# A change to a kernel

A Trainium2 kernel in Tile. Each change is traced through the code before it is run; then its result is given, and at the end why.

## The inputs

From the reference program:

~~~python
D_MODEL = 1024
BATCH = 1
SEQ = 1024
DEPTH = 1
MIX_WIDTH = D_MODEL
DIFF_WIDTH = MIX_WIDTH // 2
RET_WIDTH = MIX_WIDTH - DIFF_WIDTH
N_DIFF_HEADS = 4
DIFF_HEAD_DIM = DIFF_WIDTH // N_DIFF_HEADS // 2
DIFF_V_DIM = 2 * DIFF_HEAD_DIM
N_RET_HEADS = 4
RET_HEAD_DIM = RET_WIDTH // N_RET_HEADS
D_FF = 4 * D_MODEL
Q_BLOCK = 128
RET_CHUNK = 128
NORM_EPS = 1e-5
IN_WIDTH = 3 * DIFF_WIDTH + 4 * RET_WIDTH
kernel_name = "hybrid_diffattn_retention_block"
_first_inputs = setup_inputs
_narrow_inputs = setup_inputs
_drawn_inputs = setup_inputs
def setup_inputs(seed: int = 0) -> dict:
    key = jax.random.key(seed)
    ks = jax.random.split(key, 16)
    f32 = jnp.float32
    def nrm(k, shape, scale):
        return jax.random.normal(k, shape, f32) * scale
    return {
        "x": nrm(ks[0], (BATCH, SEQ, D_MODEL), 1.0),
        "norm1_g": 1.0 + nrm(ks[1], (DEPTH, D_MODEL), 0.02),
        "w_in": nrm(ks[2], (DEPTH, D_MODEL, IN_WIDTH), D_MODEL ** -0.5),
        "lambda_q1": nrm(ks[3], (DEPTH, DIFF_HEAD_DIM), 0.1),
        "lambda_k1": nrm(ks[4], (DEPTH, DIFF_HEAD_DIM), 0.1),
        "lambda_q2": nrm(ks[5], (DEPTH, DIFF_HEAD_DIM), 0.1),
        "lambda_k2": nrm(ks[6], (DEPTH, DIFF_HEAD_DIM), 0.1),
        "diff_norm_g": 1.0 + nrm(ks[7], (DEPTH, DIFF_V_DIM), 0.02),
        "ret_norm_g": 1.0 + nrm(ks[8], (DEPTH, RET_WIDTH), 0.02),
        "w_out": nrm(ks[9], (DEPTH, MIX_WIDTH, D_MODEL), MIX_WIDTH ** -0.5),
        "norm2_g": 1.0 + nrm(ks[10], (DEPTH, D_MODEL), 0.02),
        "w_up": nrm(ks[11], (DEPTH, D_MODEL, D_FF), D_MODEL ** -0.5),
        "w_down": nrm(ks[12], (DEPTH, D_FF, D_MODEL), D_FF ** -0.5),
        "final_norm_g": 1.0 + nrm(ks[13], (D_MODEL,), 0.02),
    }
def setup_inputs(seed=0):
    import zlib
    import numpy as np
    out = dict(_first_inputs(seed))
    spreads = {}
    factors = {'lambda_q1': 4.024,
     'lambda_k1': 2.917,
     'lambda_q2': 8.0,
     'diff_norm_g': 5.299,
     'ret_norm_g': 7.959,
     'norm2_g': 3.582,
     'final_norm_g': 2.733}
    for name, (base, spread) in spreads.items():
        noise = np.random.default_rng([zlib.crc32(name.encode()), seed]).standard_normal(out[name].shape)
        drawn = base * np.exp(spread * noise) if base else spread * noise
        out[name] = __import__('jax').numpy.asarray(drawn.astype(out[name].dtype))
    for name, factor in factors.items():
        out[name] = (out[name] * factor).astype(out[name].dtype)
    return out
def setup_inputs(seed=0):
    out = dict(_narrow_inputs(seed))
    wider = {'lambda_q2': 12.0, 'diff_norm_g': 3.99, 'ret_norm_g': 4.05, 'final_norm_g': 3.07}
    for name, times in wider.items():
        mean = out[name].mean()
        out[name] = (mean + times * (out[name] - mean)).astype(out[name].dtype)
    return out
def setup_inputs(seed=0):
    import zlib
    import numpy as np
    out = dict(_drawn_inputs(seed))
    spreads = {}
    factors = {'lambda_q2': 8.0}
    for name, (base, spread) in spreads.items():
        noise = np.random.default_rng([zlib.crc32(name.encode()), seed]).standard_normal(out[name].shape)
        drawn = base * np.exp(spread * noise) if base else spread * noise
        out[name] = __import__('jax').numpy.asarray(drawn.astype(out[name].dtype))
    for name, factor in factors.items():
        out[name] = (out[name] * factor).astype(out[name].dtype)
    return out
~~~

## The kernel

This version passes the check below.

~~~python
import math
from contextlib import ExitStack
import numpy as np
import concourse.bass as bass
import concourse.tile as tile
from concourse import mybir
from concourse._compat import with_exitstack
F32 = mybir.dt.float32
F32R = mybir.dt.float32r
AF = mybir.ActivationFunctionType
ALU = mybir.AluOpType
P = 128
S = 1024
D = 1024
NB = S // P
KC = D // P
DFF = 4096
NFU = DFF // P
NH = 4
EPS = 1e-5
LAMBDA_INIT = 0.8 - 0.6 * math.exp(-0.3 * 0)
MASKED = -1.0e30
WARM = 10
SLOTS = {"x": 16, "raw": 5, "pair": 12, "m": 5, "p": 4, "tab": 2}
@with_exitstack
def hybrid_block_kernel(
    ctx: ExitStack,
    tc: tile.TileContext,
    xT: bass.AP,
    x: bass.AP,
    w_in: bass.AP,
    w_out: bass.AP,
    w_up: bass.AP,
    w_down: bass.AP,
    gains: bass.AP,
    gf: bass.AP,
    lam_vecs: bass.AP,
    consts: bass.AP,
    decay: bass.AP,
    out: bass.AP,
):
    nc = tc.nc
    PSUM = bass.MemoryType.PSUM
    const = ctx.enter_context(tc.tile_pool(name="const", bufs=1))
    small = ctx.enter_context(tc.tile_pool(name="small", bufs=3))
    wst = ctx.enter_context(tc.tile_pool(name="wst", bufs=1))
    big = ctx.enter_context(tc.tile_pool(name="big", bufs=1))
    psU = ctx.enter_context(tc.tile_pool(name="psU", bufs=2, space=PSUM))
    psS = ctx.enter_context(tc.tile_pool(name="psS", bufs=2, space=PSUM))
    psT = ctx.enter_context(tc.tile_pool(name="psT", bufs=2, space=PSUM))
    def f(t):
        return t.bitcast(F32)
    def slot(tag, name, shape=(P, 1024), dt=F32):
        return big.tile(list(shape), dt, tag=tag, name=name, bufs=SLOTS[tag])
    def tiny(name, n=1):
        return small.tile([P, n], F32, name=name, tag=f"t{n}", bufs=12 if n < 4 else 6)
    def bank(name):
        return psU.tile([P, 512], F32, tag="u", name=name)
    def banks(name):
        return psS.tile([P, S], F32, tag="s", name=name)
    def tbank(name):
        return psT.tile([P, 512], F32, tag="t", name=name)
    def half(i):
        return slice(i * 512, i * 512 + 512)
    def blk(i):
        return slice(i * P, i * P + P)
    def split(hi, lo, src, lo_eng=None):
        nc.scalar.activation(hi, src, AF.Copy)
        (lo_eng or nc.vector).tensor_tensor(lo, src, f(hi), op=ALU.subtract)
    def weight_tiles(name, pool=None):
        raw = wst.tile([P, 1024], F32, tag="wraw", name=f"{name}_raw", bufs=2)
        if pool is None:
            hi = wst.tile([P, 1024], F32R, tag="whi", name=f"{name}_hi", bufs=2)
            lo = wst.tile([P, 1024], F32R, tag="wlo", name=f"{name}_lo", bufs=2)
        else:
            hi, lo = (slot(pool[i], f"{name}_{i}", dt=F32R) for i in range(2))
        return raw, hi, lo
    def weight(src, name, pool=None):
        raw, hi, lo = weight_tiles(name, pool)
        dst = raw if len(src.shape) == 2 else raw.rearrange("p (a b) -> p a b", a=src.shape[1])
        nc.sync.dma_start(dst, src)
        split(hi, lo, raw, nc.gpsimd)
        return hi, lo
    def rsqrt_mean(dst, ssum, n, tmp):
        nc.vector.tensor_scalar(tmp, ssum, 1.0 / n, EPS, op0=ALU.mult, op1=ALU.add)
        nc.gpsimd.tensor_tensor(dst, tmp, nhalf[:, : dst.shape[-1]], op=ALU.pow)
    gains_sb = const.tile([P, 24], F32, name="gains_sb")
    nc.sync.dma_start(gains_sb, gains)
    g1 = gains_sb[:, 0:8]
    dng = const.tile([P, 1], F32, name="dng")
    nc.vector.tensor_scalar(dng, gains_sb[:, 8:9], 1.0 - LAMBDA_INIT, None, op0=ALU.mult)
    rng = gains_sb[:, 9:13]
    g2c = gains_sb[:, 13:21]
    ident = const.tile([P, P], F32, name="ident")
    maskM = const.tile([P, P], F32, name="maskM")
    ones = const.tile([P, P], F32, name="ones")
    nc.gpsimd.memset(ones, 1.0)
    nhalf = const.tile([P, NB], F32, name="nhalf")
    nc.gpsimd.memset(nhalf, -0.5)
    warm = tbank("warm")
    for i in range(WARM):
        nc.tensor.matmul(warm[:, blk(0)], ones, ones, start=True, stop=True)
    xg_hi = [slot("x", f"xg_hi{c}", dt=F32R) for c in range(KC)]
    xg_lo = [slot("x", f"xg_lo{c}", dt=F32R) for c in range(KC)]
    x_raw = [slot("pair", f"xTraw{c}") for c in range(KC)]
    w_units = {u: weight_tiles(f"w_in{u}") for u in (0, 4)}
    def load_x(c, lo_=0, n=S):
        cs = slice(lo_, lo_ + n)
        raw, hi, lo = x_raw[c][:, cs], xg_hi[c][:, cs], xg_lo[c][:, cs]
        nc.sync.dma_start(raw, xT[blk(c), cs])
        nc.scalar.activation(hi, raw, AF.Copy, scale=g1[:, c : c + 1])
        nc.vector.scalar_tensor_tensor(
            lo, raw, g1[:, c : c + 1], f(hi), op0=ALU.mult, op1=ALU.subtract
        )
    def load_w(u, i):
        ws_ = slice(i * 256, i * 256 + 256)
        raw, hi, lo = (t[:, ws_] for t in w_units[u])
        nc.sync.dma_start(raw, w_in[u, :, ws_])
        split(hi, lo, raw, nc.gpsimd)
    load_w(0, 0)
    load_x(0, 0, 512)
    load_w(4, 0)
    load_x(0, 512, 512)
    load_x(1)
    for i in range(1, 4):
        load_w(0, i)
        load_w(4, i)
        load_x(2 * i)
        load_x(2 * i + 1)
    w_units = {u: w_units[u][1:] for u in w_units}
    nc.sync.dma_start(ident, consts[:, 1152:1280])
    ss1 = const.tile([P, NB], F32, name="ss1")
    rstd1 = const.tile([P, NB], F32, name="rstd1")
    rstdB = slot("tab", "rstdB")
    for hf in range(2):
        for b in range(hf * 4, hf * 4 + 4):
            xb = slot("pair", f"xb{b}")
            nc.sync.dma_start(xb, x[blk(b), :])
            nc.scalar.activation(xb, xb, AF.Square, accum_out=ss1[:, b : b + 1])
        if hf == 0:
            w_units[8] = weight(w_in[8], "w_in8", ("p", "p"))
        ts = slice(hf * 4, hf * 4 + 4)
        rsqrt_mean(rstd1[:, ts], ss1[:, ts], D, tiny("ms", 4))
        diag = slot("pair", f"diag{hf}", (P, 4, P))
        for i in range(4):
            b = hf * 4 + i
            nc.vector.tensor_scalar(diag[:, i, :], ident, rstd1[:, b : b + 1], None, op0=ALU.mult)
        pb = tbank(f"rstdB_ps{hf}")
        nc.tensor.matmul(pb, ones, diag.rearrange("p a b -> p (a b)"), start=True, stop=True)
        nc.scalar.activation(rstdB[:, half(hf)], pb, AF.Copy)
    tabD = slot("tab", "tabD")
    nc.sync.dma_start(tabD, consts[:, 0:1024])
    nc.sync.dma_start(maskM, consts[:, 1024:1152])
    lv = slot("p", "lv", (P, 4, 64))
    nc.sync.dma_start(lv, lam_vecs.partition_broadcast(P))
    ld = const.tile([P, 2], F32, name="ld")
    lj = slot("p", "lj", (P, 64))
    for i in range(2):
        nc.vector.tensor_tensor_reduce(
            lj, lv[:, 2 * i, :], lv[:, 2 * i + 1, :], 1.0, 0.0, ALU.mult, ALU.add, ld[:, i : i + 1]
        )
    le = const.tile([P, 2], F32, name="le")
    nc.scalar.activation(le, ld, AF.Exp)
    neglam = const.tile([P, 1], F32, name="neglam")
    nc.vector.tensor_tensor(neglam, le[:, 1:2], le[:, 0:1], op=ALU.subtract)
    nc.vector.tensor_scalar(neglam, neglam, -LAMBDA_INIT, None, op0=ALU.add)
    def proj_matmuls(ps, w, hf, c):
        whi, wlo = w
        for a, r, first, last in (
            (whi, xg_hi, c == 0, False),
            (whi, xg_lo, False, False),
            (wlo, xg_hi, False, c == KC - 1),
        ):
            nc.tensor.matmul(ps, a[:, blk(c)], r[c][:, half(hf)], start=first, stop=last)
    def evacuate(dst, ps, tab, scale):
        if scale is None:
            nc.vector.tensor_tensor(dst, ps, tab, op=ALU.mult)
        else:
            nc.vector.scalar_tensor_tensor(dst, ps, scale, tab, op0=ALU.mult, op1=ALU.mult)
    def unit(u, dst, key, row=None, scale=None):
        w = weight(w_in[u], f"w_in{u}")
        t = slot("raw", f"proj{u}")
        tab = rstdB
        if row is not None:
            tab = t
            nc.sync.dma_start(t, decay[row : row + 1, :].partition_broadcast(P))
            nc.vector.tensor_tensor(t, t, rstdB, op=ALU.mult)
        for hf in range(2):
            ps = bank(f"pj{u}_{hf}")
            for c in range(KC):
                proj_matmuls(ps, w, hf, c)
                if c % 2 and c < KC - 1:
                    yield
            evacuate(t[:, half(hf)], ps, tab[:, half(hf)], scale)
            if hf == 1:
                dst[key] = t
            yield
    def q_scale(h):
        return 2.0 ** (8.0 * (h + 1) / NH) / 8.0
    raws = [dict() for _ in range(2 * NH)]
    def projections():
        for h in range(1, NH):
            yield from unit(h, raws[h], "q", scale=q_scale(h))
            yield from unit(4 + h, raws[h], "k")
            yield from unit(8 + h, raws[h], "v")
        for h in range(NH):
            d = raws[NH + h]
            yield from unit(16 + h, d, "k", row=4 + h)
            yield from unit(12 + h, d, "q", row=h)
            yield from unit(20 + h, d, "v")
            yield from unit(24 + h, d, "g")
    def pair(src, name):
        hi, lo = slot("pair", f"{name}_hi", dt=F32R), slot("pair", f"{name}_lo", dt=F32R)
        split(hi, lo, src)
        return hi, lo
    def to_tokens(src, hi_of, lo_of, name):
        for g in range(2):
            pt = tbank(f"{name}_tr{g}")
            for i in range(4):
                nc.tensor.transpose(pt[:, blk(i)], src[:, blk(g * 4 + i)], ident)
            p4 = pt.rearrange("p (a b) -> p a b", a=4)
            nc.scalar.activation(hi_of(g), p4, AF.Copy)
            nc.vector.tensor_tensor(lo_of(g), p4, f(hi_of(g)), op=ALU.subtract)
    def values(src, name):
        vs = [slot("pair", f"{name}_{g}", (P, 4, 2, P), F32R) for g in range(2)]
        to_tokens(src, lambda g: vs[g][:, :, 0, :], lambda g: vs[g][:, :, 1, :], name)
        return lambda j: vs[j // 4][:, j % 4, :, :].rearrange("p a b -> p (a b)")
    def attention(h, mix):
        slope = 2.0 ** (-8.0 * (h + 1) / NH)
        d = raws[h]
        lower, upper = slice(0, 64), slice(64, 128)
        qt, kt = d.pop("q"), d.pop("k")
        qs = [slot("pair", f"q{h}_{m}", dt=F32R) for m in range(2)]
        ks = [slot("pair", f"k{h}_{m}", dt=F32R) for m in range(2)]
        klo = slot("pair", f"klo{h}", dt=F32R)
        for m, (own, other) in enumerate(((lower, upper), (upper, lower))):
            nc.scalar.activation(qs[m][own, :], qt[own, :], AF.Copy)
            nc.vector.tensor_tensor(
                qs[m][other, :], qt[own, :], f(qs[m][own, :]), op=ALU.subtract
            )
            nc.scalar.activation(ks[m][own, :], kt[own, :], AF.Copy)
            nc.vector.tensor_copy(ks[m][other, :], f(ks[m][own, :]))
            nc.vector.tensor_tensor(klo[own, :], kt[own, :], f(ks[m][own, :]), op=ALU.subtract)
        v = values(d.pop("v"), f"v{h}")
        o = slot("m", f"ao{h}", (P, NB, P))
        ss = tiny("ass", NB)
        rstd = tiny("arstd", NB)
        def scores(t):
            L = (t + 1) * P
            mx, sm = tiny("mx", 2), tiny("sm", 2)
            pm = []
            pss = [banks(f"sc{h}_{t}_{m}") for m in range(2)]
            for lo_ in range(0, L, 512):
                hs = slice(lo_, min(L, lo_ + 512))
                for m in range(2):
                    nc.tensor.matmul(
                        pss[m][:, hs], qs[m][:, blk(t)], ks[m][:, hs], start=True, stop=False
                    )
                for m, ms in enumerate((lower, upper)):
                    nc.tensor.matmul(
                        pss[m][:, hs], qs[m][ms, blk(t)], klo[ms, hs], start=False, stop=True
                    )
            for m in range(2):
                ps = pss[m]
                sb = slot("p", f"p{h}_{t}_{m}")
                nc.vector.tensor_tensor_reduce(
                    sb[:, :L], ps[:, :L], tabD[:, S - L : S], 1.0, -3.0e38,
                    ALU.add, ALU.max, mx[:, m : m + 1],
                )
                nm = tiny("nm")
                nc.vector.tensor_scalar(nm, mx[:, m : m + 1], -slope, None, op0=ALU.mult)
                nc.scalar.activation(
                    sb[:, :L], sb[:, :L], AF.Exp, bias=nm, scale=slope, accum_out=sm[:, m : m + 1]
                )
                pm.append(sb)
            rs = tiny("rs", 2)
            nc.vector.reciprocal(rs, sm)
            cc = tiny("cc")
            nc.vector.tensor_scalar(
                cc, rs[:, 1:2], sm[:, 0:1], neglam, op0=ALU.mult, op1=ALU.mult
            )
            nc.vector.scalar_tensor_tensor(
                pm[0][:, :L], pm[1][:, :L], cc, pm[0][:, :L], op0=ALU.mult, op1=ALU.add
            )
            return pm[0], rs
        def to_keys(t, A):
            parts = []
            for g0 in range(0, t + 1, 4):
                n = min(4, t + 1 - g0)
                pt = tbank(f"at{h}_{t}_{g0}")
                for i in range(n):
                    nc.tensor.transpose(pt[:, blk(i)], A[:, blk(g0 + i)], ident)
                a2 = slot("pair", f"a{h}_{t}_{g0}", (P, 2, 512), F32R)
                ahi, alo = a2[:, 0, : n * P], a2[:, 1, : n * P]
                nc.scalar.activation(ahi, pt[:, : n * P], AF.Copy)
                nc.vector.tensor_tensor(alo, pt[:, : n * P], f(ahi), op=ALU.subtract)
                parts += [(ahi[:, blk(i)], alo[:, blk(i)]) for i in range(n)]
            return parts
        def weighted(t, parts, rs):
            po = tbank(f"av{h}_{t}")
            for j, (ahi, alo) in enumerate(parts):
                nc.tensor.matmul(po[:, :256], ahi, v(j), start=(j == 0), stop=False)
                nc.tensor.matmul(po[:, :256], alo, v(j), start=False, stop=(j == t))
            o1 = small.tile([P, P], F32, name="o1", tag="o", bufs=2)
            nc.scalar.activation(o1, po[:, P:256], AF.Copy, scale=rs[:, 0:1])
            nc.vector.scalar_tensor_tensor(
                o[:, t, :], po[:, 0:P], rs[:, 0:1], o1, op0=ALU.mult, op1=ALU.add
            )
            oj = small.tile([P, P], F32, name="oj", tag="oj", bufs=1)
            nc.scalar.activation(oj, o[:, t, :], AF.Square, accum_out=ss[:, t : t + 1])
        def finish(g):
            gs = slice(g * 4, g * 4 + 4)
            rsqrt_mean(rstd[:, gs], ss[:, gs], P, tiny("ams", 4))
            pt = tbank(f"amt{h}_{g}")
            for i in range(4):
                t = g * 4 + i
                nc.scalar.activation(o[:, t, :], o[:, t, :], AF.Copy, scale=rstd[:, t : t + 1])
                nc.tensor.transpose(pt[:, blk(i)], o[:, t, :], ident)
            nc.scalar.activation(mix[:, half(g)], pt, AF.Copy, scale=dng)
        yield 3
        ahead = scores(0)
        yield 2
        for n in range(len(late)):
            late.pop(0)()
        for t in range(NB):
            A, rs = ahead
            if t + 1 < NB:
                ahead = scores(t + 1)
            parts = to_keys(t, A)
            yield 1.4
            weighted(t, parts, rs)
            if t == 5:
                finish(0)
            yield 1.2
        late.append(lambda: finish(1))
    def retention(h, mix):
        d = raws[NH + h]
        kt = d.pop("k")
        khi, klo = pair(kt, f"k_r{h}")
        qt = d.pop("q")
        qs = [slot("pair", f"q_r{h}_{g}", (P, 4, 2, P), F32R) for g in range(2)]
        for g in range(2):
            q4 = qt[:, half(g)].rearrange("p (a b) -> p a b", a=4)
            split(qs[g][:, :, 0, :], qs[g][:, :, 1, :], q4)
        kd = [slot("pair", f"kd{h}_{i}", (P, NB, P), F32R) for i in range(2)]
        to_tokens(
            kt,
            lambda g: kd[0][:, g * 4 : g * 4 + 4, :],
            lambda g: kd[1][:, g * 4 : g * 4 + 4, :],
            f"kd{h}",
        )
        yield 1.5
        v = values(d.pop("v"), f"v_r{h}")
        yield 2
        gt = d.pop("g")
        sg = slot("tab", f"sg{h}")
        nc.scalar.activation(sg, gt, AF.Sigmoid)
        nc.vector.tensor_tensor(gt, gt, sg, op=ALU.mult)
        o = slot("m", f"ro{h}", (P, NB, P))
        ss = tiny("rss", NB)
        rstd = tiny("rrstd", NB)
        pst = banks(f"state{h}")
        def steps():
            st = None
            step = 0
            for g in range(2):
                ps = banks(f"rs{h}_{g}")
                for i in range(4):
                    c = g * 4 + i
                    q2 = qs[g][:, i, :, :].rearrange("p a b -> p (a b)")
                    o2 = i * 256
                    nc.tensor.matmul(
                        ps[:, o2 : o2 + 256], khi[:, blk(c)], q2, start=(i % 2 == 0), stop=False,
                        skip_group_check=True,
                    )
                    nc.tensor.matmul(
                        ps[:, o2 : o2 + P], klo[:, blk(c)], q2[:, :P], start=False, stop=True,
                        skip_group_check=True,
                    )
                p4 = ps.rearrange("p (a t b) -> p a t b", a=4, t=2)
                w = slot("tab", f"rw{h}_{g}", (P, 4, P))
                nc.scalar.activation(w, p4[:, :, 1, :], AF.Copy)
                nc.vector.tensor_tensor(w, p4[:, :, 0, :], w, op=ALU.add)
                nc.vector.tensor_tensor(
                    w, w, maskM.unsqueeze(1).to_broadcast([P, 4, P]), op=ALU.mult
                )
                a2 = slot("pair", f"ra{h}_{g}", (P, 2, 512), F32R)
                ahi, alo = a2[:, 0, :], a2[:, 1, :]
                split(ahi, alo, w.rearrange("p a b -> p (a b)"))
                yield step
                step += 1
                for i in range(4):
                    c = g * 4 + i
                    po = tbank(f"rp{h}_{c}")[:, :256]
                    if c:
                        for a in range(2):
                            nc.tensor.matmul(po, qs[g][:, i, a, :], st, start=(a == 0), stop=False)
                    nc.tensor.matmul(po, ahi[:, blk(i)], v(c), start=(c == 0), stop=False)
                    nc.tensor.matmul(po, alo[:, blk(i)], v(c), start=False, stop=True)
                    if c < NB - 1:
                        for a in range(2):
                            nc.tensor.matmul(
                                pst[:, :256], kd[a][:, c, :], v(c),
                                start=(c == 0 and a == 0), stop=(a == 1), skip_group_check=True,
                            )
                        s1 = small.tile([P, P], F32, name="s1", tag="s1", bufs=1)
                        nc.scalar.activation(s1, pst[:, P:256], AF.Copy)
                        nc.vector.tensor_tensor(s1, pst[:, :P], s1, op=ALU.add)
                        st = small.tile([P, 256], F32R, name="st", bufs=2, tag="st")
                        split(st[:, :P], st[:, P:], s1)
                    o1 = small.tile([P, P], F32, name="o1", tag="o", bufs=2)
                    nc.scalar.activation(o1, po[:, P:256], AF.Copy)
                    nc.vector.tensor_tensor(o[:, c, :], po[:, 0:P], o1, op=ALU.add)
                    oj = small.tile([P, P], F32, name="oj", tag="oj", bufs=1)
                    nc.scalar.activation(oj, o[:, c, :], AF.Square, accum_out=ss[:, c : c + 1])
                    yield step
                    step += 1
        def finish(g):
            gs = slice(g * 4, g * 4 + 4)
            rsqrt_mean(rstd[:, gs], ss[:, gs], P, tiny("rms", 4))
            pt2 = tbank(f"rmt{h}_{g}")
            for i in range(4):
                c = g * 4 + i
                nc.scalar.activation(o[:, c, :], o[:, c, :], AF.Copy, scale=rstd[:, c : c + 1])
                nc.tensor.transpose(pt2[:, blk(i)], o[:, c, :], ident)
            nc.vector.scalar_tensor_tensor(
                mix[:, half(g)], pt2, rng[:, h : h + 1], gt[:, half(g)], op0=ALU.mult, op1=ALU.mult
            )
        for step in steps():
            yield 3 if step in (0, 5) else 2.25
            if step == 0:
                for n in range(len(late)):
                    late.pop(0)()
            if step == 6:
                finish(0)
        if h < NH - 1:
            late.append(lambda: finish(1))
        else:
            finish(1)
    mixes = {}
    mix_parts = {}
    x1 = {}
    def out_pass(th, ch):
        two = banks(f"op{th}{ch}")
        ps = [two[:, half(0)], two[:, half(1)], bank(f"op{th}{ch}_2"), bank(f"op{th}{ch}_3")]
        for hd in range(2 * NH):
            if hd % 2 == 0:
                src = w_out[hd * P : hd * P + 256, half(ch)].rearrange("(i p) c -> p i c", p=P)
                whi, wlo = weight(src, f"w_out{th}{ch}{hd}")
            if ch == 0:
                m2 = slot("x", f"mx{hd}_{th}", (P, 2, 512), F32R)
                split(m2[:, 0, :], m2[:, 1, :], mixes[hd][:, half(th)])
                mix_parts[hd, th] = (m2[:, 0, :], m2[:, 1, :])
            mhi, mlo = mix_parts[hd, th]
            ws_ = half(hd % 2)
            for b in range(4):
                for m, r, first, last in (
                    (mhi, whi, hd == 0, False),
                    (mlo, whi, False, False),
                    (mhi, wlo, False, hd == 2 * NH - 1),
                ):
                    nc.tensor.matmul(ps[b], m[:, blk(b)], r[:, ws_], start=first, stop=last)
            yield
        for b in range(4):
            xb = x1[th * 4 + b][:, half(ch)]
            nc.vector.tensor_tensor(xb, ps[b], xb, op=ALU.add)
    ps0 = {}
    for hf in range(2):
        ps0[8, hf] = bank(f"pj8_{hf}")
    for u in (0, 4):
        t = banks(f"pj{u}")
        ps0[u, 0], ps0[u, 1] = t[:, half(0)], t[:, half(1)]
    for c in range(KC):
        for u in (0, 4):
            for hf in range(2):
                proj_matmuls(ps0[u, hf], w_units[u], hf, c)
    for u, key, scale in ((0, "q", q_scale(0)), (4, "k", None)):
        t = slot("raw", f"proj{u}")
        for hf in range(2):
            evacuate(t[:, half(hf)], ps0[u, hf], rstdB[:, half(hf)], scale)
        raws[0][key] = t
    t = slot("raw", "proj8")
    for hf in range(2):
        for c in range(KC):
            proj_matmuls(ps0[8, hf], w_units[8], hf, c)
        evacuate(t[:, half(hf)], ps0[8, hf], rstdB[:, half(hf)], None)
    raws[0]["v"] = t
    filler = projections()
    def fill(n=1):
        for _ in range(n):
            next(filler, None)
    def need(h, keys):
        while not all(k in raws[h] for k in keys):
            next(filler)
    late = []
    owed = 8
    def run(chain, rate=1):
        nonlocal owed
        for eighths in chain:
            owed += eighths * rate
            if owed >= 1:
                fill(int(owed))
                owed -= int(owed)
    for h in range(NH):
        need(h, "qkv")
        mixes[h] = slot("m", f"mix{h}")
        run(attention(h, mixes[h]))
    for h in range(NH):
        need(NH + h, "qkvg")
        mixes[NH + h] = slot("p", f"mix{NH + h}")
        if h == NH - 1:
            fill(100)
            filler = out_pass(0, 0)
            owed = 0.5
            run(retention(h, mixes[NH + h]), 0.25)
        else:
            run(retention(h, mixes[NH + h]))
    for b in range(NB):
        x1[b] = slot("raw" if b < 4 else "pair", f"x1_{b}")
        nc.sync.dma_start(x1[b], x[blk(b), :])
    fill(100)
    hh, hl = {}, {}
    ss2 = const.tile([P, NB], F32, name="ss2")
    r2 = const.tile([P, NB], F32, name="r2")
    def second_norm(th):
        for c in range(KC):
            if c % 2 == 0:
                hi2 = slot("x", f"hh{th}{c}", (P, 2, 512), F32R)
                lo2 = slot("x", f"hl{th}{c}", (P, 2, 512), F32R)
            hi, lo = hi2[:, c % 2, :], lo2[:, c % 2, :]
            pt = tbank(f"hT{th}_{c}")
            for i in range(4):
                nc.tensor.transpose(pt[:, blk(i)], x1[th * 4 + i][:, blk(c)], ident)
            nc.scalar.activation(hi, pt, AF.Copy, scale=g2c[:, c : c + 1])
            nc.vector.scalar_tensor_tensor(
                lo, pt, g2c[:, c : c + 1], f(hi), op0=ALU.mult, op1=ALU.subtract
            )
            hh[th, c], hl[th, c] = hi, lo
            yield
        for b in range(th * 4, th * 4 + 4):
            junk = slot("pair", f"sq2_{b}")
            nc.scalar.activation(junk, x1[b], AF.Square, accum_out=ss2[:, b : b + 1])
        ts = slice(th * 4, th * 4 + 4)
        nc.vector.tensor_scalar(r2[:, ts], ss2[:, ts], 1.0 / D, EPS, op0=ALU.mult, op1=ALU.add)
        nc.vector.reciprocal(r2[:, ts], r2[:, ts])
        yield
    w_ups, ups, ws = {}, {}, {}
    def up(u, hf):
        if hf == 0:
            ups[u] = slot("m", f"up_hi{u}", dt=F32R), slot("p", f"up_lo{u}", dt=F32R)
        whi, wlo = w_ups[u]
        ps = bank(f"up{u}_{hf}")
        for c in range(KC):
            hi, lo = hh[hf, c], hl[hf, c]
            for a, r, first, last in (
                (whi, hi, c == 0, False),
                (whi, lo, False, False),
                (wlo, hi, False, c == KC - 1),
            ):
                nc.tensor.matmul(ps, a[:, blk(c)], r, start=first, stop=last)
        t = slot("pair", f"relu{u}_{hf}", (P, 512))
        nc.scalar.activation(t, ps, AF.Relu)
        nc.scalar.activation(t, t, AF.Square)
        split(ups[u][0][:, half(hf)], ups[u][1][:, half(hf)], t)
    def down_matmuls(ps, us, b, hf):
        hs = half(hf)
        for k, u in enumerate(us):
            (uhi, ulo), (whi, wlo) = ups[u], ws[u]
            for a, r, first, stop in (
                (uhi, whi, k == 0, False),
                (ulo, whi, False, False),
                (uhi, wlo, False, k == len(us) - 1),
            ):
                nc.tensor.matmul(ps, a[:, blk(b)], r[:, hs], start=first, stop=stop)
    def down(us, b):
        ps = banks(f"dn{us[0]}_{b}")
        for hf in range(2):
            down_matmuls(ps[:, half(hf)], us, b, hf)
        nc.vector.scalar_tensor_tensor(
            x1[b], ps, r2[:, b : b + 1], x1[b], op0=ALU.mult, op1=ALU.add
        )
    def last_down(us, b):
        halves = [half(0), half(1)] if b == NB - 1 else [slice(0, D)]
        ssum = tiny("sf", 2)
        junk = slot("pair", f"sqf{b}")
        if len(halves) == 1:
            down(us, b)
        for hf, hs in enumerate(halves):
            if len(halves) == 2:
                ps = bank(f"dl{b}_{hf}")
                down_matmuls(ps, us, b, hf)
                nc.vector.scalar_tensor_tensor(
                    x1[b][:, hs], ps, r2[:, b : b + 1], x1[b][:, hs], op0=ALU.mult, op1=ALU.add
                )
            nc.scalar.activation(
                junk[:, hs], x1[b][:, hs], AF.Square, accum_out=ssum[:, hf : hf + 1]
            )
        mf, rf = tiny("mf"), tiny("rf")
        if len(halves) == 2:
            nc.vector.tensor_tensor(ssum[:, 0:1], ssum[:, 0:1], ssum[:, 1:2], op=ALU.add)
        rsqrt_mean(rf, ssum[:, 0:1], D, mf)
        y = slot("m", f"y{b}")
        for hs in halves:
            nc.vector.scalar_tensor_tensor(
                y[:, hs], x1[b][:, hs], rf, gfB[:, hs], op0=ALU.mult, op1=ALU.mult
            )
            nc.sync.dma_start(out[blk(b), hs], y[:, hs])
    def load_up(u):
        if u < NFU:
            w_ups[u] = weight(w_up[u], f"w_up{u}")
    def load_down(u):
        if u < NFU:
            ws[u] = weight(w_down[blk(u), :], f"w_dn{u}", ("pair", "tab" if u % 2 else "pair"))
    for _ in out_pass(0, 1):
        pass
    filler = second_norm(0)
    for ch in range(2):
        for n, _ in enumerate(out_pass(1, ch)):
            fill(n % 2)
    fill()
    load_up(0)
    load_up(1)
    filler = second_norm(1)
    up(0, 0)
    fill(2)
    up(1, 0)
    fill(100)
    load_down(0)
    load_down(1)
    up(0, 1)
    up(1, 1)
    load_up(2)
    gfB = slot("raw", "gfB")
    nc.sync.dma_start(gfB, gf.partition_broadcast(P))
    for c in range(1, NFU // 2 + 1):
        us = (2 * c - 2, 2 * c - 1)
        for b in range(NB):
            (down if c < NFU // 2 else last_down)(us, b)
            if b == 0:
                load_up(2 * c + 1)
            elif b == 2:
                load_down(2 * c)
            elif b == 4:
                load_down(2 * c + 1)
            elif b == 6:
                load_up(2 * c + 2)
            if b % 2 == 1 and c < NFU // 2:
                up(2 * c + b // 4, b // 2 % 2)
def _constants():
    i = np.arange(P)[:, None]
    c = np.arange(S)[None, :]
    dist = (c - (S - P) - i).astype(np.float64)
    tabD = np.where(dist <= 0, dist, MASKED)
    mask = (np.arange(P)[:, None] <= np.arange(P)[None, :]).astype(np.float64)
    consts = np.concatenate([tabD, mask, np.eye(P)], axis=1).astype(np.float32)
    log_g = np.log1p(-np.exp2(-5.0 - np.arange(NH, dtype=np.float64)))[:, None]
    pos = np.arange(S, dtype=np.float64)[None, :]
    decay = np.concatenate(
        [np.exp(log_g * pos), np.exp(-log_g * pos) * P**-0.5], axis=0
    ).astype(np.float32)
    return consts, decay
def _arrays(inputs):
    a = {k: np.asarray(v) for k, v in inputs.items()}
    x = a["x"][0]
    w_in = a["w_in"][0]
    nu = w_in.shape[1] // P
    def units(w):
        n = w.shape[1] // P
        return w.reshape(KC, P, n, P).transpose(2, 1, 0, 3).reshape(n, P, D)
    gains = np.zeros((P, 24), np.float32)
    gains[:, 0:8] = a["norm1_g"][0].reshape(KC, P).T
    gains[:, 8] = a["diff_norm_g"][0]
    gains[:, 9:13] = a["ret_norm_g"][0].reshape(NH, P).T
    gains[:, 13:21] = a["norm2_g"][0].reshape(KC, P).T
    consts, decay = _constants()
    lam = np.stack([a[f"lambda_{n}"][0] for n in ("q1", "k1", "q2", "k2")])
    arrays = {
        "xT": x.T,
        "x": x,
        "w_in": units(w_in),
        "w_out": a["w_out"][0],
        "w_up": units(a["w_up"][0]),
        "w_down": a["w_down"][0],
        "gains": gains,
        "gf": a["final_norm_g"],
        "lam_vecs": lam,
        "consts": consts,
        "decay": decay,
    }
    return {k: np.ascontiguousarray(v) for k, v in arrays.items()}
def kernel(**inputs):
    import concourse.bacc as bacc
    from concourse.bass_utils import run_bass_kernel_spmd
    arrays = _arrays(inputs)
    nc = bacc.Bacc("TRN2", target_bir_lowering=False, num_devices=1)
    args = {
        k: nc.dram_tensor(f"in_{k}", v.shape, mybir.dt.from_np(v.dtype), kind="ExternalInput").ap()
        for k, v in arrays.items()
    }
    out = nc.dram_tensor("out_y", (S, D), F32, kind="ExternalOutput").ap()
    with tile.TileContext(nc) as tc:
        hybrid_block_kernel(tc, **args, out=out)
    r = run_bass_kernel_spmd(nc, [{f"in_{k}": v for k, v in arrays.items()}], core_ids=[0])
    return r.results[0]["out_y"].reshape(1, S, D)
~~~

## The check

Each version is built for the chip and then run in the instruction-level simulator with its race detector on. The run must end, and the outputs must be finite and agree with the reference within bounds. A version can fail by a data race, a semaphore race, a deadlock, NaN or inf, wrong values, a read of memory that it has not written, or a refusal by the build. The simulator fills memory that was never written with NaN and refuses most reads of bytes that still belong to an earlier tile. Tile gives a tile its slot at its first write; tiles of one tag take their slots in the order in which the code first writes them, while other ready work may be reordered; a deadlock over slots is found when the kernel is built. The race detector takes semaphore waits and drains, with what follows from them, as order. Queue order serves between TensorE's matmuls and transposes, except in the row-tile case below; on another engine it does not order a compute instruction's write after an earlier compute instruction's read, whatever the distance. It also counts as data races, when nothing orders them, two engines on one PSUM bank and 32-partition quadrant, reads included; two matmuls from different row tiles of one tiling mode into one bank and quadrant; and two Pool instructions in which different Q7 cores both read or both write the same 16 partitions, the cores being counted from each operand's start partition. A wait on an engine's compute instruction covers its earlier compute instructions. Most reads of SBUF or PSUM bytes last written under another tensor's name are refused, padding included.

## Change 1, to the kernel above

~~~diff
--- before.py
+++ after.py
@@ -43,6 +43,7 @@
     PSUM = bass.MemoryType.PSUM
     const = ctx.enter_context(tc.tile_pool(name="const", bufs=1))
     small = ctx.enter_context(tc.tile_pool(name="small", bufs=3))
+    dram = ctx.enter_context(tc.tile_pool(name="dram", bufs=1, space=bass.MemoryType.DRAM))
     wst = ctx.enter_context(tc.tile_pool(name="wst", bufs=1))
     big = ctx.enter_context(tc.tile_pool(name="big", bufs=1))
     psU = ctx.enter_context(tc.tile_pool(name="psU", bufs=2, space=PSUM))
@@ -519,133 +520,292 @@
         x1[b] = slot("raw" if b < 4 else "pair", f"x1_{b}")
         nc.sync.dma_start(x1[b], x[blk(b), :])
     fill(100)
-    hh, hl = {}, {}
-    ss2 = const.tile([P, NB], F32, name="ss2")
+    ss2 = const.tile([P, 2, NB], F32, name="ss2")
     r2 = const.tile([P, NB], F32, name="r2")
+    x1_dram = [dram.tile([P, D], F32, name=f"x1d{b}", tag=f"x1d{b}", bufs=1) for b in range(NB)]
+    hf32, hops = {}, {}
+    def squares(th, ch):
+        for b in range(th * 4, th * 4 + 4):
+            junk = slot("tab", f"sq2_{b}_{ch}", (P, 512))
+            nc.scalar.activation(
+                junk, x1[b][:, half(ch)], AF.Square, accum_out=ss2[:, ch, b : b + 1]
+            )
+    def h_operand(name, src2, tag):
+        hi = slot(tag, f"h{name}_hi", (P, 2, 512), F32R)
+        lo = slot(tag, f"h{name}_lo", (P, 2, 512), F32R)
+        split(hi, lo, src2)
+        return hi, lo
     def second_norm(th):
-        for c in range(KC):
-            if c % 2 == 0:
-                hi2 = slot("x", f"hh{th}{c}", (P, 2, 512), F32R)
-                lo2 = slot("x", f"hl{th}{c}", (P, 2, 512), F32R)
-            hi, lo = hi2[:, c % 2, :], lo2[:, c % 2, :]
-            pt = tbank(f"hT{th}_{c}")
-            for i in range(4):
-                nc.tensor.transpose(pt[:, blk(i)], x1[th * 4 + i][:, blk(c)], ident)
-            nc.scalar.activation(hi, pt, AF.Copy, scale=g2c[:, c : c + 1])
+        ts = slice(th * 4, th * 4 + 4)
+        nc.vector.tensor_tensor(ss2[:, 0, ts], ss2[:, 0, ts], ss2[:, 1, ts], op=ALU.add)
+        rsqrt_mean(r2[:, ts], ss2[:, 0, ts], D, tiny("n2", 4))
+        xn = []
+        for b in range(th * 4, th * 4 + 4):
+            t = slot("pair", f"xn{b}")
+            nc.vector.tensor_scalar(t, x1[b], r2[:, b : b + 1], None, op0=ALU.mult)
+            nc.sync.dma_start(x1_dram[b], x1[b])
+            xn.append(t)
+        yield
+        for kk in range(2):
+            for cp in range(2):
+                tag = ("m" if kk == 0 else "p") if th else "tab" if kk and cp else "pair"
+                t2 = slot(tag, f"hf{th}{kk}{cp}", (P, 2, 512))
+                for i in range(2):
+                    c = kk * 4 + cp * 2 + i
+                    pt = tbank(f"hT{th}_{c}")
+                    for j in range(4):
+                        nc.tensor.transpose(pt[:, blk(j)], xn[j][:, blk(c)], ident)
+                    nc.scalar.activation(t2[:, i, :], pt, AF.Copy, scale=g2c[:, c : c + 1])
+                hf32[kk, th, cp] = t2
+                if th == 0 or kk == 1:
+                    hops[f"B{kk + 1}{th + 1}", cp] = h_operand(f"B{kk + 1}{th + 1}_{cp}", t2, "x")
+                yield
+    def h_sums(cp):
+        b11, b21 = hf32[0, 0, cp], hf32[1, 0, cp]
+        b12, b22 = hf32[0, 1, cp], hf32[1, 1, cp]
+        sub = ALU.subtract
+        nc.vector.tensor_tensor(b11, b12, b11, op=sub)
+        hops["T1", cp] = h_operand(f"T1_{cp}", b11, "pair")
+        nc.vector.tensor_tensor(b12, b22, b12, op=sub)
+        nc.vector.tensor_tensor(b22, b22, b11, op=sub)
+        hops["T2", cp] = h_operand(f"T2_{cp}", b22, "x")
+        hops["T3", cp] = h_operand(f"T3_{cp}", b12, "pair")
+        nc.vector.tensor_tensor(b21, b21, b22, op=sub)
+        hops["T4", cp] = h_operand(f"T4_{cp}", b21, "pair")
+    NP = NFU // 2
+    U_KEYS = ("A11", "S1", "S2", "S4", "S3", "A12", "A22")
+    u_dram = {
+        (k, g): dram.tile([P, 2, 512], F32, name=f"ud_{k}_{g}", tag=f"ud_{k}_{g}", bufs=1)
+        for k in U_KEYS
+        for g in range(NP // 2)
+    }
+    def w_ops(p):
+        ra, rb = (slot("raw", f"wu{2 * p + i}") for i in range(2))
+        nc.sync.dma_start(ra, w_up[2 * p])
+        nc.sync.dma_start(rb, w_up[2 * p + 1])
+        ops = {}
+        hi, lo = (wst.tile([P, 1024], F32R, tag=f"w{n}", name=f"aa_{n}{p}", bufs=2) for n in ("hi", "lo"))
+        split(hi, lo, ra)
+        ops["A11"], ops["A12"] = (hi[:, half(0)], lo[:, half(0)]), (hi[:, half(1)], lo[:, half(1)])
+        yield ops
+        sb = slot("tab", f"ws{p}")
+        tt = nc.vector.tensor_tensor
+        s1, s2 = sb[:, half(1)], sb[:, half(0)]
+        tt(s1, rb[:, half(0)], rb[:, half(1)], op=ALU.add)
+        tt(s2, s1, ra[:, half(0)], op=ALU.subtract)
+        hi, lo = (wst.tile([P, 1024], F32R, tag=f"w{n}", name=f"ss_{n}{p}", bufs=2) for n in ("hi", "lo"))
+        split(hi, lo, sb)
+        ops["S2"], ops["S1"] = (hi[:, half(0)], lo[:, half(0)]), (hi[:, half(1)], lo[:, half(1)])
+        yield
+        tt(rb[:, half(0)], ra[:, half(0)], rb[:, half(0)], op=ALU.subtract)
+        s3 = slot("m", f"s3_{p}", (P, 2, 512), F32R)
+        split(s3[:, 0, :], s3[:, 1, :], rb[:, half(0)])
+        ops["S3"] = s3[:, 0, :], s3[:, 1, :]
+        hi, lo = (wst.tile([P, 1024], F32R, tag="wraw", name=f"as_{n}{p}", bufs=2) for n in ("hi", "lo"))
+        split(hi[:, half(0)], lo[:, half(0)], rb[:, half(1)])
+        ops["A22"] = hi[:, half(0)], lo[:, half(0)]
+        yield
+        tt(ra[:, half(1)], ra[:, half(1)], s2, op=ALU.subtract)
+        split(hi[:, half(1)], lo[:, half(1)], ra[:, half(1)])
+        ops["S4"] = hi[:, half(1)], lo[:, half(1)]
+        yield
+    def up_product(ps, a, bname, first=True, last=True):
+        ahi, alo = a
+        for c in range(4):
+            bhi, blo = (t[:, c % 2, :] for t in hops[bname, c // 2])
+            for l, r, f_, s_ in (
+                (ahi, bhi, c == 0, False),
+                (ahi, blo, False, False),
+                (alo, bhi, False, c == 3),
+            ):
+                nc.tensor.matmul(
+                    ps, l[:, blk(c)], r, start=first and f_, stop=s_, skip_group_check=True
+                )
+    up_state = {}
+    def up_head(p):
+        gen = w_ops(p)
+        ops = next(gen)
+        X = bank(f"upX{p}")
+        YW = banks(f"upYW{p}")
+        Y, W = YW[:, half(0)], YW[:, half(1)]
+        up_product(X, ops["A11"], "B11")
+        sc = slot("m" if p == 1 else "raw", f"s{p}", (P, 2, 512))
+        nc.scalar.activation(sc[:, 0, :], X, AF.Copy)
+        up_product(Y, ops["A12"], "B21")
+        ca = slot("p", f"ca{p}")
+        nc.vector.tensor_tensor(ca[:, half(0)], Y, sc[:, 0, :], op=ALU.add)
+        up_state[p] = gen, ops, X, W, sc, ca
+    def up_middle(p):
+        gen, ops, X, W, sc, ca = up_state[p]
+        next(gen)
+        up_product(X, ops["S2"], "T2", first=False)
+        nc.scalar.activation(sc[:, 1, :], X, AF.Copy)
+        up_product(W, ops["S1"], "T1")
+        next(gen)
+        up_product(X, ops["S3"], "T3", first=False)
+        nc.scalar.activation(sc[:, 0, :], X, AF.Copy)
+        nc.vector.tensor_tensor(ca[:, half(1)], W, sc[:, 0, :], op=ALU.add)
+        next(gen)
+    def store(key, p, src):
+        nc.sync.dma_start(u_dram[key, p // 2][:, p % 2, :], src)
+    def relu2(t):
+        nc.scalar.activation(t, t, AF.Relu)
+        nc.scalar.activation(t, t, AF.Square)
+    def up_tail(p):
+        gen, ops, X, W, sc, ca = up_state.pop(p)
+        Z = tbank(f"upZ{p}")
+        up_product(Z, ops["A22"], "T4")
+        cb = slot("m", f"cb{p}")
+        nc.vector.tensor_tensor(cb[:, half(0)], Z, sc[:, 0, :], op=ALU.add)
+        up_product(W, ops["S4"], "B22", first=False)
+        nc.vector.tensor_tensor(cb[:, half(1)], W, sc[:, 1, :], op=ALU.add)
+        relu2(ca)
+        store("A11", p, ca[:, half(0)])
+        store("A22", p, ca[:, half(1)])
+        relu2(cb)
+        store("A12", p, cb[:, half(0)])
+        tt = nc.vector.tensor_tensor
+        a11, a22, a12, a21 = ca[:, half(0)], ca[:, half(1)], cb[:, half(0)], cb[:, half(1)]
+        sa = slot("m", f"sa{p}")
+        sb = slot("p", f"sb{p}")
+        s1, s2, s4 = sa[:, half(0)], sa[:, half(1)], sb[:, half(0)]
+        tt(s1, a21, a22, op=ALU.add)
+        store("S1", p, s1)
+        tt(s2, s1, a11, op=ALU.subtract)
+        store("S2", p, s2)
+        tt(s4, a12, s2, op=ALU.subtract)
+        store("S4", p, s4)
+        tt(sb[:, half(1)], a11, a21, op=ALU.subtract)
+        store("S3", p, sb[:, half(1)])
+    t12 = {}
+    def down_right(key, g):
+        def load(k, n):
+            t = slot("raw", f"dw{key}{g}{k}{n}", (P, 2, 512))
+            nc.sync.dma_start(t, w_down[k, n, g].rearrange("p (a b) -> p a b", a=2))
+            return t
+        sub = ALU.subtract
+        tt = nc.vector.tensor_tensor
+        if key == "B11":
+            return load(0, 0)
+        if key == "T1":
+            b12, b11 = load(0, 1), load(0, 0)
+            t12[g] = t = slot("pair", f"t1_{g}", (P, 2, 512))
+            tt(t, b12, b11, op=sub)
+            return t
+        if key == "T2":
+            b22, t = load(1, 1), t12[g]
+            tt(t, b22, t, op=sub)
+            return t
+        if key == "B22":
+            return load(1, 1)
+        if key == "T3":
+            b22, b12 = load(1, 1), load(0, 1)
+            tt(b12, b22, b12, op=sub)
+            return b12
+        if key == "B21":
+            return load(1, 0)
+        b21 = load(1, 0)
+        tt(b21, b21, t12[g], op=sub)
+        return b21
+    def down_ops(akey, bkey, g):
+        a = slot("raw", f"da{akey}{g}", (P, 2, 512))
+        nc.sync.dma_start(a, u_dram[akey, g])
+        ops = []
+        for n, src in (("a", a), ("b", down_right(bkey, g))):
+            hi = slot("x", f"d{n}hi{akey}{g}", (P, 2, 512), F32R)
+            lo = slot("x", f"d{n}lo{akey}{g}", (P, 2, 512), F32R)
+            split(hi, lo, src)
+            ops += [hi, lo]
+        return ops
+    def down_matmuls(ps, ops, b, first, last):
+        ahi, alo, bhi, blo = ops
+        for j in range(2):
+            for l, r, f_, s_ in (
+                (ahi, bhi, j == 0, False),
+                (ahi, blo, False, False),
+                (alo, bhi, False, j == 1),
+            ):
+                nc.tensor.matmul(
+                    ps, l[:, j, blk(b)], r[:, j, :],
+                    start=first and f_, stop=last and s_, skip_group_check=True,
+                )
+    def add_to(b, hf, ps):
+        xb = x1[b][:, half(hf)]
+        nc.vector.tensor_tensor(xb, ps, xb, op=ALU.add)
+    def final_norm(b):
+        junk = slot("raw", f"sqf{b}")
+        ssum, mf, rf = tiny("sf"), tiny("mf"), tiny("rf")
+        nc.scalar.activation(junk, x1[b], AF.Square, accum_out=ssum)
+        rsqrt_mean(rf, ssum, D, mf)
+        y = slot("raw", f"y{b}")
+        for hf in range(2):
             nc.vector.scalar_tensor_tensor(
-                lo, pt, g2c[:, c : c + 1], f(hi), op0=ALU.mult, op1=ALU.subtract
+                y[:, half(hf)], x1[b][:, half(hf)], rf, gfB[:, half(hf)], op0=ALU.mult, op1=ALU.mult
             )
-            hh[th, c], hl[th, c] = hi, lo
-            yield
-        for b in range(th * 4, th * 4 + 4):
-            junk = slot("pair", f"sq2_{b}")
-            nc.scalar.activation(junk, x1[b], AF.Square, accum_out=ss2[:, b : b + 1])
-        ts = slice(th * 4, th * 4 + 4)
-        nc.vector.tensor_scalar(r2[:, ts], ss2[:, ts], 1.0 / D, EPS, op0=ALU.mult, op1=ALU.add)
-        nc.vector.reciprocal(r2[:, ts], r2[:, ts])
-        yield
-    w_ups, ups, ws = {}, {}, {}
-    def up(u, hf):
-        if hf == 0:
-            ups[u] = slot("m", f"up_hi{u}", dt=F32R), slot("p", f"up_lo{u}", dt=F32R)
-        whi, wlo = w_ups[u]
-        ps = bank(f"up{u}_{hf}")
-        for c in range(KC):
-            hi, lo = hh[hf, c], hl[hf, c]
-            for a, r, first, last in (
-                (whi, hi, c == 0, False),
-                (whi, lo, False, False),
-                (wlo, hi, False, c == KC - 1),
-            ):
-                nc.tensor.matmul(ps, a[:, blk(c)], r, start=first, stop=last)
-        t = slot("pair", f"relu{u}_{hf}", (P, 512))
-        nc.scalar.activation(t, ps, AF.Relu)
-        nc.scalar.activation(t, t, AF.Square)
-        split(ups[u][0][:, half(hf)], ups[u][1][:, half(hf)], t)
-    def down_matmuls(ps, us, b, hf):
-        hs = half(hf)
-        for k, u in enumerate(us):
-            (uhi, ulo), (whi, wlo) = ups[u], ws[u]
-            for a, r, first, stop in (
-                (uhi, whi, k == 0, False),
-                (ulo, whi, False, False),
-                (uhi, wlo, False, k == len(us) - 1),
-            ):
-                nc.tensor.matmul(ps, a[:, blk(b)], r[:, hs], start=first, stop=stop)
-    def down(us, b):
-        ps = banks(f"dn{us[0]}_{b}")
-        for hf in range(2):
-            down_matmuls(ps[:, half(hf)], us, b, hf)
-        nc.vector.scalar_tensor_tensor(
-            x1[b], ps, r2[:, b : b + 1], x1[b], op0=ALU.mult, op1=ALU.add
-        )
-    def last_down(us, b):
-        halves = [half(0), half(1)] if b == NB - 1 else [slice(0, D)]
-        ssum = tiny("sf", 2)
-        junk = slot("pair", f"sqf{b}")
-        if len(halves) == 1:
-            down(us, b)
-        for hf, hs in enumerate(halves):
-            if len(halves) == 2:
-                ps = bank(f"dl{b}_{hf}")
-                down_matmuls(ps, us, b, hf)
-                nc.vector.scalar_tensor_tensor(
-                    x1[b][:, hs], ps, r2[:, b : b + 1], x1[b][:, hs], op0=ALU.mult, op1=ALU.add
-                )
-            nc.scalar.activation(
-                junk[:, hs], x1[b][:, hs], AF.Square, accum_out=ssum[:, hf : hf + 1]
-            )
-        mf, rf = tiny("mf"), tiny("rf")
-        if len(halves) == 2:
-            nc.vector.tensor_tensor(ssum[:, 0:1], ssum[:, 0:1], ssum[:, 1:2], op=ALU.add)
-        rsqrt_mean(rf, ssum[:, 0:1], D, mf)
-        y = slot("m", f"y{b}")
-        for hs in halves:
-            nc.vector.scalar_tensor_tensor(
-                y[:, hs], x1[b][:, hs], rf, gfB[:, hs], op0=ALU.mult, op1=ALU.mult
-            )
-            nc.sync.dma_start(out[blk(b), hs], y[:, hs])
-    def load_up(u):
-        if u < NFU:
-            w_ups[u] = weight(w_up[u], f"w_up{u}")
-    def load_down(u):
-        if u < NFU:
-            ws[u] = weight(w_down[blk(u), :], f"w_dn{u}", ("pair", "tab" if u % 2 else "pair"))
+            nc.sync.dma_start(out[blk(b), half(hf)], y[:, half(hf)])
     for _ in out_pass(0, 1):
         pass
+    squares(0, 0)
+    squares(0, 1)
     filler = second_norm(0)
     for ch in range(2):
         for n, _ in enumerate(out_pass(1, ch)):
             fill(n % 2)
-    fill()
-    load_up(0)
-    load_up(1)
-    filler = second_norm(1)
-    up(0, 0)
-    fill(2)
-    up(1, 0)
+        squares(1, ch)
     fill(100)
-    load_down(0)
-    load_down(1)
-    up(0, 1)
-    up(1, 1)
-    load_up(2)
-    gfB = slot("raw", "gfB")
+    up_head(0)
+    up_head(1)
+    for _ in second_norm(1):
+        pass
+    for cp in range(2):
+        h_sums(cp)
+    for p in range(NP):
+        up_middle(p)
+        if p and p + 1 < NP:
+            up_head(p + 1)
+        up_tail(p)
+    for b in range(NB):
+        x1[b] = slot("m" if b < 5 else "p", f"x1r{b}")
+        nc.sync.dma_start(x1[b], x1_dram[b])
+    gfB = slot("tab", "gfB")
     nc.sync.dma_start(gfB, gf.partition_broadcast(P))
-    for c in range(1, NFU // 2 + 1):
-        us = (2 * c - 2, 2 * c - 1)
-        for b in range(NB):
-            (down if c < NFU // 2 else last_down)(us, b)
-            if b == 0:
-                load_up(2 * c + 1)
-            elif b == 2:
-                load_down(2 * c)
-            elif b == 4:
-                load_down(2 * c + 1)
-            elif b == 6:
-                load_up(2 * c + 2)
-            if b % 2 == 1 and c < NFU // 2:
-                up(2 * c + b // 4, b // 2 % 2)
+    plan = (
+        ("A11", "B11", "X", True, ((0, 0),)),
+        ("S1", "T1", "Y", True, ((1, 1),)),
+        ("S2", "T2", "X", False, ((0, 1),)),
+        ("S4", "B22", "Y", False, ((0, 1),)),
+        ("S3", "T3", "X", False, ((1, 0), (1, 1))),
+        ("A12", "B21", "Y", True, ((0, 0),)),
+        ("A22", "T4", "X", True, ((1, 0),)),
+    )
+    NG = NP // 2
+    LAST = 4
+    ps = {}
+    for i, (ak, bk, which, fresh, adds) in enumerate(plan):
+        if fresh:
+            if which == "X":
+                t = [banks(f"dX{i}_{n}") for n in range(2)]
+                ps[which] = [t[b // 2][:, half(b % 2)] for b in range(4)]
+            else:
+                ps[which] = [bank(f"dY{i}_0"), bank(f"dY{i}_1"), tbank(f"dY{i}_2"), tbank(f"dY{i}_3")]
+        tail = i == len(plan) - 1
+        kept = []
+        for g in range(NG):
+            ops = down_ops(ak, bk, g)
+            if tail and g >= NG - LAST:
+                kept.append((g, ops))
+                continue
+            for b in range(4):
+                down_matmuls(ps[which][b], ops, b, fresh and g == 0, g == NG - 1)
+        for b in range(4):
+            for g, ops in kept:
+                down_matmuls(ps[which][b], ops, b, False, g == NG - 1)
+            for th, hf in adds:
+                add_to(th * 4 + b, hf, ps[which][b])
+            if i == len(plan) - 2:
+                final_norm(b)
+            elif tail:
+                final_norm(4 + b)
 def _constants():
     i = np.arange(P)[:, None]
     c = np.arange(S)[None, :]
@@ -680,7 +840,7 @@
         "w_in": units(w_in),
         "w_out": a["w_out"][0],
         "w_up": units(a["w_up"][0]),
-        "w_down": a["w_down"][0],
+        "w_down": a["w_down"][0].reshape(NFU // 4, 2, 2, P, 2, 512).transpose(2, 4, 0, 3, 1, 5).reshape(2, 2, NFU // 4, P, 1024),
         "gains": gains,
         "gf": a["final_norm_g"],
         "lam_vecs": lam,
~~~

### Trace

1. The diff in order:
 - New DRAM pool `dram`.
 - `ss2` becomes [P,2,8]; `x1_dram` is eight DRAM tiles; `squares` uses tag `tab`.
 - `second_norm` scales x1 first, stores x1 to DRAM and transposes into `hf32` (tags pair, tab, m, p) and `hops` (tag x).
 - `h_sums` forms T1 to T4 (pair, x).
 - `w_ops`, `up_head`, `up_middle` and `up_tail` use tags raw, m, p, tab, whi, wlo and wraw, plus all three PSUM pools, and store to `u_dram`.
 - `down_right`, `down_ops`, `down_matmuls`, `add_to` and `final_norm` use raw, x and pair.
 - The driver reloads x1 into m and p and runs a seven-product `plan`.
 - `w_down` becomes a (2,2,8,128,1024) array on the host.

2. Does the host layout match? Row = ((g·2+j)·2+k)·128+p, column = n·512+c. `transpose(2, 4, 0, 3, 1, 5)` gives (k,n,g,p,j,c), and the last two merge to 1024. Unit 4g+2j+k = 2(2g+j)+k, so pair p=2g+j and member k. `load` views it as [P,2,512] with j in the middle, matching `u_dram[key, p // 2][:, p % 2, :]`. It agrees.

3. Up algebra. `ra` holds unit 2p and `rb` unit 2p+1; their halves are the two K halves. S1=rb0+rb1, S2=S1−A11, S3=A11−A21, S4=A12−S2. In `h_sums`, `b11` becomes T1=B12−B11, `b12` becomes T3=B22−B12, `b22` becomes T2=B22−T1, `b21` becomes B21−T2, the negated T4. X=P1, copied to sc0; Y+sc0=C11. X+=S2T2 gives U2 in sc1; W=S1T1; X+=S3T3 gives U3 in sc0; W+U3=C22. Z+U3=C21 with the sign already turned. W+=S4B22, plus U2, is C12. B11, B21 and B22 operands are split before the sums overwrite the sources. The identity holds.

4. Down algebra. Here A is tokens by features, so A12 is unit 2p+1 on tokens 0, which is C21 = `cb[:, half(0)]`, and a21 is `cb[:, half(1)]`. The code unpacks `a12, a21` in that order. The plan: X=P1 to (0,0); Y=P5 to (1,1); X+P6 to (0,1); Y+P3 to (0,1); X+P7 to (1,0) and (1,1); P2 to (0,0); P4' to (1,0). Every quadrant sums correctly. `t12[g]` is T1, then T2 in place, then read for T4, in plan order.

5. Is the norm scale lost, since `add_to` has no r2? `second_norm` now multiplies x1 by `r2` from `rsqrt_mean`, so relu² is already normalised; earlier r2 was the reciprocal mean square applied afterwards. Equivalent. `squares` writes both `ch` planes of `ss2` for each b before the add: for th=1, each pass ends before its `squares(1, ch)`.

6. Does `second_norm(0)` complete? Fills occur at n=1,3,5,7 in two passes, eight in all, against five yields; `fill(100)` also follows. `w_ops` has four yields: one `next` in head and three in middle, so no StopIteration.

7. Tag x, 16 slots. mx*_0 ends with `out_pass(0, 1)`. Then 8 mx*_1 + 4 B11 + 4 B21 = 16. After mx*_1: B11, B21, B22, T2 at 4 each = 16. Down: 4 per group; the kept groups 4 to 7 need 16, while groups 0 to 3 have their matmuls earlier. No cycle.

8. Tag pair, 12. x1_4..7 (4) + xn0..3 (4) + three hf = 11; the same with xn4..7 once xn0..3 go. `h_sums(0)`: three hf + 6 = 9, dropping to hf01 + 6 = 7. `h_sums(1)`: T1 9, T3 11 at most, with hf01 dead after T2's subtract and before T4, so T4 ends at 12. In down, 8 t12 tiles. Fits.

9. Tag raw, 5. x1_0..3 are released after the DRAM store and xn. Heads 0 and 1: ra0, rb0, sc0, ra1, rb1 = 5, with sc1 put on m. Later head p+1 adds ra, rb, sc beside sc_p: 4. Down needs da plus two loads; `final_norm` two. No first write waits on a user that depends on it.

10. Tags m, p and tab. `second_norm(1)`: m holds sc1 and two hf = 3; p holds ca0, ca1 and two hf = 4, exactly full. The hf leave in `h_sums`, before sb0. tail(1): ca1, ca2, sb1 = 3. m in tail(1): sc1, cb1, sa1, within 5. tab: hf11 plus one junk or ws. After the loop x1r takes 5 m and 3 p; gfB takes tab.

11. wst tags. whi order is aa0, aa1, ss0, ss1, aa2, ss2: aa ends in its head and ss in its middle, so two buffers suffice. wraw holds as_hi and as_lo of pair p until tail(p); the next pair comes in middle(p+1), after tail(p). Both halves of each are written before their own reads.

12. PSUM. psU 2 + psS 4 + psT 2 = 8 banks. head(2) comes after middle(1): X0 and X1 are done, and YW0 ended in tail(0). Down: X on both `banks`, Y on two `bank` and two `tbank`. i=5 reallocates Y after the i=3 adds; i=6 reallocates X after the i=4 adds.

13. Accumulation bits. The Trainium skill's PSUM page says the first matmul's flag clears the whole bank and later ones add where bits are set. Y and W are different 2 KiB halves; every other group owns one bank. `start=first and f_` fires once per fresh group: at c=0 or j=0, g=0. The kept groups pass False, after g=0 began the bank. Continuing after an engine read is permitted by the same page. DVE operands hold at most one PSUM input each; no GpSimd op meets PSUM.

14. DRAM roundtrip: could the load overtake the store? The skill's DMA page says queue order does not serve. The accesses go through tiles of the `dram` pool, so Tile records store-to-load dependencies and issues completion waits. Each `u_dram` key and g receives both p%2 halves before its `da` load; x1_dram receives full rows once, after all adds to those rows.

15. Final outputs: rows 0..3 finish at i=5 with all their adds; rows 4..7 at i=6. Both halves are stored. Legality: F32R tiles under wraw have the same byte size; SBUF growth is 32 bytes in `ss2`.

16. The riskiest new access is the reload through `nc.sync.dma_start(a, u_dram[akey, g])`, closed by the DRAM tile's tracked stores; next, the full pair, p and x slot counts, closed above. Winograd adds some rounding, but the hi/lo splits keep nearly fp32 accuracy. A pass is forecast.

Verdict before the run: it passes the check (chance of passing: 84 in 100).

### Result

The version passed the check. It also gave the right result on a Trainium2 chip.

## Why change 1 passed

A near version deadlocked:

~~~text
DeadlockException: Deadlock detected!
Tile as_hi1_5810 (needed by I-5812, InstActivation from kernel.py::69) is waiting for a slot of tag 'wraw' of pool 'wst' (bufs=2); all of that tag's slots are held by as_hi0_5708, as_lo0_5709.
Tile hT4_1_lo_5669 (needed by I-5671, InstTensorTensor from kernel.py::70) is waiting for a slot of tag 'pair' of pool 'big' (bufs=12); all of that tag's slots are held by hT1_0_hi_5633, hT1_0_lo_5634, hT1_1_hi_5653, hT1_1_lo_5654, hT3_0_hi_5643, hT3_0_lo_5644, hT3_1_hi_5663, hT3_1_lo_5664, hT4_0_hi_5648, hT4_0_lo_5649, hT4_1_hi_5668, hf011_5361.
[cut]
~~~

From that version to this one:

~~~diff
--- before.py
+++ after.py
@@ -549,5 +549,6 @@
         for kk in range(2):
             for cp in range(2):
-                t2 = slot("pair" if th == 0 else "m" if kk == 0 else "p", f"hf{th}{kk}{cp}", (P, 2, 512))
+                tag = ("m" if kk == 0 else "p") if th else "tab" if kk and cp else "pair"
+                t2 = slot(tag, f"hf{th}{kk}{cp}", (P, 2, 512))
                 for i in range(2):
                     c = kk * 4 + cp * 2 + i
~~~

The tightest place is tag `pair` (12 slots) in `h_sums(1)`. T1, T3 and T4 each take a hi and a lo tile there, per `cp`: 2 × 6 = 12, all held until the products that read them. So no `hf` tile may still sit in `pair` when T4's lo is first written. `hf001` ends with T2's subtract, before that. `hf011` does not: it is `b21`, the very source that `h_operand(f"T4_{cp}", b21, "pair")` splits.

The line that keeps it right is `tag = ("m" if kk == 0 else "p") if th else "tab" if kk and cp else "pair"`, which puts `hf011` in `tab`. `tab` has two slots; the `squares` junk tiles can turn over in the other, and `ws0` comes only in `up_middle(0)`.

The near version put all four `th == 0` tiles in `pair`. Its message lists eleven T tiles plus `hf011_5361`, twelve in all, with `hT4_1_lo_5669` waiting. That lo is what would release `hf011`, so it waits on itself. The other wait, `as_hi1_5810` on `wraw`, likely follows: pair 0's `as` tiles feed `up_product(Z, ops["A22"], "T4")`, which needs the missing T4 lo.

The rule, a slot is freed only after its tile's last use, read or write, comes from the message and Tile's slot handling.

The trace in hindsight. Step 8 decided it: it counts hf01 + 6 = 7 after `h_sums(0)`, 9 at T1, and "T4 ends at 12", which recounts correctly as 6 + 6 with `hf001` gone and `hf011` in `tab` (step 10). Step 16 ranks the DRAM reload first and only then "the full pair, p and x slot counts"; the near version's run shows `pair` failing when one more tile stays in it. Step 14 rests partly on a guess that the builder tracks DRAM pool tiles like on-chip ones. The pass settles that doubt for the simulator, along with the exactly full `x` and `p` tags; the chip run gave the right result too.

To carry over. When a change rewrites tiles in place and splits them into operands of the same tag, count that tag at the last split with its source still held, since the source cannot be released until the split's second output has a slot.
